# A change to a kernel

A Trainium2 kernel in raw Bass. Each change is traced through the code before it is run; then its result is given, and at the end why.

## The inputs

From the reference program:

~~~python
D_MODEL = 1024
BATCH = 1
SEQ = 128
DEPTH = 4
DEC_BATCH = 1
DEC_SEQ = 128
PAST_LEN = 128
GRID_W = 64
N_MIXERS = 3
N_A = (DEPTH + 2) // 3
N_B = (DEPTH + 1) // 3
N_C = DEPTH // 3
NORM_EPS = 1e-6
D_FF = 256 * ((8 * D_MODEL // 3 + 255) // 256)
FFN_CONV = 3
ML_D_IN = 2 * D_MODEL
ML_HEADS = 4
ML_DK = ML_D_IN // (2 * ML_HEADS)
ML_DV = ML_D_IN // ML_HEADS
ML_CONV = 3
ML_CHUNK = 128
HEAD_DIM = 64
SWA_HEADS = D_MODEL // HEAD_DIM
SWA_KV = SWA_HEADS // 4
SWA_WINDOW = 128
Q_BLOCK = 128
ROPE_BASE = 10000.0
NA_HEADS = D_MODEL // HEAD_DIM
NA_KH = 8
NA_KW = 16
NEG_INF = -1e30
kernel_name = 'hybrid_mlstm_swa_natten_diffusion_step'
~~~

The reference program's inputs, by name, type and shape:

~~~text
x_prompt: float32 [1, 128, 1024]
x_sample: float32 [1, 128, 1024]
state_mlstm_C: float32 [1, 2, 2, 4, 256, 512]
state_mlstm_n: float32 [1, 2, 2, 4, 256]
state_mlstm_m: float32 [1, 2, 2, 4]
cache_swa_k: float32 [1, 1, 4, 128, 64]
cache_swa_v: float32 [1, 1, 4, 128, 64]
cache_na_k: float32 [1, 1, 16, 128, 64]
cache_na_v: float32 [1, 1, 16, 128, 64]
c: float32 [1, 1024]
c_ctx: float32 [1024]
ada_w: float32 [4, 1024, 6144]
ada_b: float32 [4, 6144]
norm_w: float32 [4, 2, 1024]
final_norm_w: float32 [1024]
ffn_w_up: float32 [4, 1024, 5632]
ffn_conv_w: float32 [4, 3, 5632]
ffn_conv_b: float32 [4, 5632]
ffn_w_down: float32 [4, 2816, 1024]
ml_w_up: float32 [2, 1024, 4096]
ml_conv_w: float32 [2, 3, 2048]
ml_conv_b: float32 [2, 2048]
ml_w_qk: float32 [2, 2048, 2048]
ml_w_v: float32 [2, 2048, 2048]
ml_w_gate: float32 [2, 2048, 16]
ml_b_gate: float32 [2, 16]
ml_norm_w: float32 [2, 2048]
ml_skip: float32 [2, 2048]
ml_w_down: float32 [2, 2048, 1024]
swa_w_qkv: float32 [1, 1024, 1536]
swa_sink: float32 [1, 16]
swa_w_o: float32 [1, 1024, 1024]
na_w_qkv: float32 [1, 1024, 3072]
na_rpb: float32 [1, 16, 15, 31]
na_w_o: float32 [1, 1024, 1024]
~~~

## The kernel

This version passes the check below. Parts that the changes do not touch are left out, as marked.

~~~python
import math
import numpy as np
import concourse.bass as bass
import concourse.mybir as mybir
F32 = mybir.dt.float32
F32R = mybir.dt.float32r
ALU = mybir.AluOpType
ACT = mybir.ActivationFunctionType
AX_X = mybir.AxisListType.X
P = 128
D = 1024
DEPTH = 4
T = 128
NS = 2
TOK = NS * T
KD = D // P
# ... lines 17 to 19 left out
DIN = 2 * D
KI = DIN // P
# ... lines 22 to 25 left out
NH = D // HD
# ... lines 27 to 41 left out
_SMALL = [("ident", 128), ("mask_f", 128), ("mask_b", 128), ("na_mask", 128), ("ones", 1), ("cos", 64),
          ("sin", 64), ("ffn_conv_w", DEPTH * 3 * FB), ("ffn_conv_b", DEPTH * FB), ("norm_w", DEPTH * 2 * KD),
          ("ml_conv_w", 2 * 3 * KI), ("ml_conv_b", 2 * KI), ("ml_norm_w", 2 * KI), ("ml_skip", 2 * KI),
          ("n0", 2 * 16), ("m0", 2), ("b_gate", 2), ("sink", NH), ("final_w", KD), ("cond", 2 * KD), ("ada_c", 2 * KD)]
COL = {}
_at = 0
for _name, _n in _SMALL:
# ... lines 49 to 60 stand in the diff
WIDE = [r for r in range(2 * DEPTH) if r % 2 or MIXER[r // 2] == "mlstm"]
def stream_order():
    order = []
    adas = iter([("ada", i, g) for i in range(DEPTH) for g in range(ADA_TILES)
                 if (i, g // ADA_PHASE) != (COLUMN_LAYER, 1)])
    def fill(count):
        order.extend(next(adas) for _ in range(count))
# ... lines 68 to 130 left out
def chunked(w, k0, nk, c0, nc):
    return w[k0 * P:(k0 + nk) * P, c0:c0 + nc].reshape(nk, P, nc).transpose(1, 0, 2).reshape(P, nk * nc)
def unit(u, nk):
    if nk == KD and u < 4 * nk:
        half, rest = divmod(u, 2 * nk)
# ... lines 136 to 144 stand in the diff
        pair, k, rest = unit(u, w.shape[0] // P)
        o = 2 * pair + rest
        out.append(w[k * P:(k + 1) * P, o * P:(o + 1) * P])
    return np.concatenate(out, 1)
def host_tile(tile, w):
# ... lines 150 to 246 left out
def build(nc, io):
    base = (nc.sbuf_base + 63) // 64 * 64
    KB = 1024
    def sb(name, cols, dt, at, rows=P):
# ... lines 251 to 255 left out
    H = sb("H", 2 * KD * TOK, F32R, 72 * KB)
    rA, rB, rX, rT, rW = 88 * KB, 120 * KB, 152 * KB, 168 * KB, 184 * KB
    A = sb("A", 2 * KI * TOK, F32R, rA)
    A_hi, A_lo = A[:, 0:KI * TOK], A[:, KI * TOK:2 * KI * TOK]
    A_both = A[:, :].rearrange("p (e k t) -> p k e t", e=2, t=TOK)
    B = sb("B", 2 * KI * TOK, F32R, rB)
    B_hi, B_lo = B[:, 0:KI * TOK], B[:, KI * TOK:2 * KI * TOK]
    B_both = B[:, :].rearrange("p (e k t) -> p k e t", e=2, t=TOK)
    XCS = sb("XCS", KI * TOK, F32, rX)
# ... lines 265 to 277 left out
    xa = sb("xa", KD * TOK, F32, rT)
    hf = [sb(f"hf{b}", 2 * TOK, F32, rT + 8 * KB + 2 * KB * b) for b in range(2)]
# ... lines 280 to 294 left out
    wide = [sb(f"wide{b}", 2 * T, F32, rW + 4 * KB + KB * b) for b in range(2)]
# ... lines 296 to 313 left out
    bias = sb("bias", NH * T, F32, rX + 8 * KB)
    yrow = sb("yrow", NS * D, F32, rA + 8 * KB)
    at = 192 * KB
# ... lines 317 to 325 left out
    coef_b = small_sb("coef_b", KD * NS)
    coef_g = [small_sb(f"coef_g{v}", KD * NS) for v in range(2)]
# ... lines 328 to 353 left out
    ACC, UP, ADA_PS, MISC = ps[0:4], ps[4:6], ps[6], ps[7]
# ... lines 355 to 360 left out
    def v3(ap, b):
        return ap.rearrange("p (a b) -> p a b", b=b)
    def halves(u):
        return UPS[u % 3][:, :].rearrange("p (b e t) -> p b e t", e=2, t=TOK)
    def beside(t, g, e):
        return t[:, g * 1024:(g + 1) * 1024].rearrange("p (k e t) -> p k e t", e=2, t=TOK)[:, :, e]
# ... lines 367 to 373 stand in the diff
        rows_kept bc_even bc_odd arg_done e_done em_done qs_done p_done den_mm den_done qs2_done qs_hi_done qs_lo_done pt_done var_done
        root_done hn_done ht_mm hc_done kw_done cn_mm cn_evac n_mm n_evac c_landed n_landed m_done m_landed
        z_silu z_mul z_hi z_lo
        up_hi up_sum tg_done cg_half cg_done tv_done cv_half cv_done sg_done gt_done ghi_done glo_done
        cache_landed bias_landed row_a row_d row_k row_v roped tq_mm tq_a tq_d tk_mm tk_a tk_d kv_landed
        s_mm nm_done exp_done esink_in esink_done rsum_done pn_done pt_mm pt_a pt_d o_mm o_hi o_lo
        xa_done yt_mm yrow_a yrow_d y_landed""".split()
    S = {n: nc.alloc_semaphore(n) for n in names}
# ... lines 382 to 385 left out
    def split_hi(act, n, halves=(0, 1)):
# ... lines 387 to 390 left out
        for h in halves:
            m = 2 * n + h
            if m >= SPL:
                act.wait_ge(S["half_used"], m - SPL + 1)
            act.activation(spl_hi[m % SPL][:, :], raw[r % RAW][:, h * HALF:(h + 1) * HALF],
                           ACT.Copy).then_inc(S["hi_done"], 1)
    def split_lo(dve, n, halves=(0, 1)):
# ... lines 398 to 400 left out
        for h in halves:
            m = 2 * n + h
            dve.wait_ge(S["hi_done"], m + 1)
            dve.tensor_tensor(spl_lo[m % SPL][:, :], raw[r % RAW][:, h * HALF:(h + 1) * HALF],
                              spl_hi[m % SPL][:, :].bitcast(F32), ALU.subtract).then_inc(S["lo_done"], 1)
    def tile_used(eng, n):
        eng.wait_ge(S["half_used"], 2 * n + 2)
    def pair_used(eng, n0, nk, pair):
# ... lines 409 to 420 stand in the diff
    def y_columns(s, g):
        return yrow[:, s * D + g * TOK:s * D + (g + 1) * TOK]
    class Link:
        def __init__(self, eng, name):
            self.eng, self.sem, self.n = eng, S[name], 0
        def __call__(self, ins):
            ins.then_inc(self.sem, 1)
# ... lines 428 to 430 left out
    with nc.Block() as block:
        @block.sync
        def _(sp):
# ... lines 434 to 455 left out
            sp.dma_start(io["y_prompt"][0, :, 0:512], yrow[:, 0:512]).then_inc(S["y_landed"], 16)
            sp.wait_ge(S["yrow_d"], 2)
            sp.dma_start(io["y_prompt"][0, :, 512:D], yrow[:, 512:D]).then_inc(S["y_landed"], 16)
            sp.wait_ge(S["yrow_d"], 4)
# ... lines 460 to 472 stand in the diff
                            x_hi, x_lo = chunk(k0 + 4 * h + k)
                            out = bank[:, b * TOK:(b + 1) * TOK]
                            st = first and h == 0 and b == 0 and k == 0
                            en = last and h == 1 and b == 1 and k == 3
                            pe.matmul(out, w_hi, x_hi, start=st, stop=False, skip_group_check=True)
                            pe.matmul(out, w_hi, x_lo, start=False, stop=False, skip_group_check=True)
                            mm = pe.matmul(out, w_lo, x_hi, start=False, stop=en, skip_group_check=True)
                    mm.then_inc(S["half_used"], 1)
            def queries_keys(n, k0, banks):
                for h in range(2):
                    m = 2 * n + h
                    pe.wait_ge(S["lo_done"], m + 1)
                    for k in range(4):
                        kk = k0 + 4 * h + k
                        blocks = [slice(k * 256 + b * P, k * 256 + b * P + P) for b in range(2)]
                        for b, c in enumerate(blocks):
                            pe.matmul(v3(banks[b][:, :], TOK), spl_hi[m % SPL][:, c], B_both[:, kk], start=kk == 0, stop=False,
                                      skip_group_check=True)
                        for b, c in enumerate(blocks):
                            mm = pe.matmul(banks[b][:, 0:TOK], spl_lo[m % SPL][:, c], B_both[:, kk, 0], start=False,
                                           stop=kk == KI - 1, skip_group_check=True)
                    mm.then_inc(S["half_used"], 1)
            def wide_up(n, banks, norm=None):
                for h in range(2):
                    m = 2 * n + h
# ... lines 498 to 505 stand in the diff
                                      start=kk == 0, stop=False, skip_group_check=True)
                        for b, c in enumerate(blocks):
                            mm = pe.matmul(banks[:, b * 512:b * 512 + TOK], spl_lo[m % SPL][:, c],
                                           H[:, kk * 512:kk * 512 + TOK], start=False, stop=kk == KD - 1,
                                           skip_group_check=True)
                    mm.then_inc(S["half_used"], 1)
            def rows_stationary(n, chunk, first, last, free=None):
                for h in range(2):
                    m = 2 * n + h
                    pe.wait_ge(S["lo_done"], m + 1)
                    for s in range(NS):
                        if first and h == 0:
                            free(s)
                        a_hi, a_lo = chunk(h, s)
                        for a, parts in ((a_hi, (spl_hi, spl_lo)), (a_lo, (spl_hi,))):
                            for w in parts:
                                for c in range(2):
                                    st = first and h == 0 and a is a_hi and w is spl_hi
                                    en = last and h == 1 and a is a_lo
# ... lines 525 to 538 stand in the diff
                                mm = pe.matmul(banks[s][:, :], a, w[m % SPL][:, k * 512:(k + 1) * 512],
                                               start=t == h == k == 0 and a is a_hi and w is spl_hi,
                                               stop=t == h == k == 1 and a is a_lo, skip_group_check=True)
                    mm.then_inc(S["half_used"], 1)
            def project_wide(n0, t, nk, r, rows, chunk, ready):
                for h in range(2):
# ... lines 545 to 547 left out
                    for c in range(0, 8, 2):
                        pair, k, _ = unit(16 * t + 8 * h + c, nk)
                        blocks = [slice((c + o) * P, (c + o + 1) * P) for o in range(2)]
                        x_hi, x_lo = chunk(k)
                        st, en = k == 0, k == nk - 1
                        if pair < 3:
                            for o, b in enumerate(blocks):
                                bank = ps[2 * pair + o]
                                pe.matmul(v3(bank[:, :], TOK) if nk == KI else bank[:, :], spl_hi[m % SPL][:, b], rows(k),
                                          start=st, stop=False, skip_group_check=True)
                            for o, b in enumerate(blocks):
# ... lines 559 to 572 stand in the diff
                    m = 2 * (n0 + t) + h
                    pe.wait_ge(S["lo_done"], m + 1)
                    if ready is not None:
                        ready(2 * t + h)
                    for c in range(8):
# ... lines 578 to 585 stand in the diff
                    mm.then_inc(S["half_used"], 1)
            def ada(i, g):
                phase, k = divmod(g, ADA_PHASE)
                r = POS["ada", i, g]
                if k == 0 and i + phase:
                    pe.wait_ge(S["modT_done"], mod_index(i, phase))
                landed(pe, r)
                for j in range(4):
                    mm = pe.matmul(ADA_PS[32 * j:32 * j + ADA_M, 0:ADA_N], cond_wide[:, k * ADA_M:(k + 1) * ADA_M],
                                   raw[r % RAW][:, j * ADA_N:(j + 1) * ADA_N], start=k == 0, stop=k == ADA_PHASE - 1,
                                   skip_group_check=True)
                mm.then_inc(S["ada_used"], 1)
            adas = iter(ADAS)
            def fill(count):
                for _ in range(count):
                    _, i, g = next(adas)
                    ada(i, g)
# ... lines 603 to 614 left out
            def square_sums(q):
                pe.wait_ge(S["sqa_done"], 3 * (q + 1))
                for s in range(NS):
                    pe.matmul(MISC[:, s:s + 1], sqa[:, s * T:(s + 1) * T], sc("ones"), start=s == 0, stop=False,
                              skip_group_check=True)
                for c in range(2):
                    pe.wait_ge(S["sq_done"], 5 * q + 4 + c)
                    for s in range(NS):
                        mm = pe.matmul(MISC[:, s:s + 1], sq[1][:, c * TOK + s * T:c * TOK + (s + 1) * T], sc("ones"),
                                       start=False, stop=c == 1, skip_group_check=True)
                mm.then_inc(S["ssq_mm"], 1)
            def roots(q):
                pe.wait_ge(S["rstd_done"], q + 1)
                for s in range(NS):
                    mm = pe.matmul(MISC[:, TOK + s * T:TOK + (s + 1) * T], rstd[:, s:s + 1].to_broadcast([P, P]), ident,
# ... lines 630 to 636 stand in the diff
                    normalisers()
                if late:
                    state(1, MH - 1, range(2))
                if q:
                    fill(before)
# ... lines 642 to 649 left out
            def mlstm(i):
# ... lines 651 to 659 left out
                for k in range(KI):
                    w_hi, w_lo = wg_hi[:, 16 * k:16 * k + 16], wg_lo[:, 16 * k:16 * k + 16]
# ... lines 662 to 672 left out
                for b in range(2):
                    for hs in range(4 * b, 4 * b + 4):
# ... lines 675 to 677 left out
                        for c in range(2):
                            mm = pe.matmul(ACC[b][:, (hs % 4) * T:(hs % 4 + 1) * T], col(K, 2 * h + c, s),
                                           col(Q, 2 * h + c, s), start=hs % 4 == 0 and c == 0, stop=c == 1,
                                           skip_group_check=True)
# ... lines 682 to 731 left out
            def denominators(j, h):
# ... lines 733 to 737 left out
                pe.matmul(UP[0][:, :], sc("ones").to_broadcast([P, P]), Pw[h % 2][:, :], start=True, stop=False,
                          skip_group_check=True)
# ... lines 740 to 746 left out
            def values(i, j, h):
# ... lines 748 to 754 left out
                for d in range(2):
# ... lines 756 to 762 left out
                    mm.then_inc(S["half_used"], 1)
# ... lines 764 to 789 left out
            def attention(i):
                a = i - 1
                nb = 4 if a == 0 else 8
                A, B = (ACC[0], ACC[1]), (UP[1], MISC)
# ... lines 794 to 844 left out
                def values(u):
# ... lines 846 to 852 left out
                    for pair in range(2):
                        for src in range(1 + s):
                            for e in range(2):
# ... lines 856 to 861 left out
                                mm = pe.matmul(UP[0][HD * e:HD * e + HD, pair * T:(pair + 1) * T], vals, PTa[s][:, o:o + T],
                                               start=pair == 0 and src == 0, stop=src == s, skip_group_check=True)
                    mm.then_inc(S["o_mm"], 1)
                def output_half(h):
                    pe.wait_ge(S["o_lo"], 8 * a + 4)
# ... lines 867 to 873 stand in the diff
                    pe.wait_ge(S["cache_landed"], 16)
                    keys(0)
                    pe.wait_ge(S["row_k"], 2)
                    pe.wait_ge(S["row_v"], 2)
                    half_rows(("q", i, 1, 0), A)
# ... lines 879 to 916 left out
                    output_half(1)
                    weights(7)
                    values(6)
                    fill(2)
                    values(7)
# ... lines 922 to 928 stand in the diff
                    half_rows(("qkv", i, 2, 0, 0), A)
                    pe.wait_ge(S["row_a"], 4)
                    pe.wait_ge(S["row_d"], 4)
                    pe.wait_ge(S["cache_landed"], 32)
                    pe.wait_ge(S["tq_a"], 3)
# ... lines 934 to 1039 left out
            for g in range(4):
                if g == 3:
                    square_sums(2 * DEPTH)
                if g < 2:
                    pe.wait_ge(S["x_done"], 5 * (2 * DEPTH - 1) + 3)
# ... lines 1045 to 1052 left out
        def _(act):
            def copy(out, in_, sem, scale=1.0):
                act.activation(out, in_, ACT.Copy, scale=scale).then_inc(S[sem], 1)
            def square(q, pair):
                if pair % 2 == 0 and 3 * q + pair > 0:
                    act.wait_ge(S["sqa_done"], 3 * q + pair - 1)
                elif pair == 1 and q:
                    act.wait_ge(S["ssq_mm"], q)
                elif pair == 3:
                    act.wait_ge(S["sqa_done"], 3 * q + 1)
                parts = 2 if pair == 3 else 1
                for c in range(parts):
                    if q == 0:
                        act.wait_ge(S["x_loaded"], 16)
                    else:
                        act.wait_ge(S["x_done"], 5 * (q - 1) + pair + c + 1)
                    o = slice(c * 512 // parts, (c + 1) * 512 // parts)
                    act.activation(sq[pair % 2][:, o], x[:, pair * 512 + o.start:pair * 512 + o.stop], ACT.Square
                                   ).then_inc(S["sq_done"], 1)
            def norm(q):
                late = q == 2 * DEPTH - 1
                if q in (1, 2 * DEPTH - 1):
                    normalisers(q // (2 * DEPTH - 1))
# ... lines 1076 to 1083 stand in the diff
                for t in range(begin, count):
                    split_hi(act, n0 + t + 1)
                    for pair in ends_pair(nk, t - 1):
                        square(q, pair)
                square(q, 3)
            def splits(n0, count):
# ... lines 1090 to 1093 left out
            def mlstm(i):
# ... lines 1095 to 1121 left out
                for g in range(4):
                    split_hi(act, n0 + 2 * g + 1)
                    if g == 0:
                        act.wait_ge(S["gates_mm"], j + 1)
                        act.activation(g16[0:16, :], MISC[0:16, 0:TOK], ACT.Identity,
                                       bias=sc("b_gate", j, rows=16)).then_inc(S["g16_done"], 1)
# ... lines 1128 to 1132 left out
                    if g == 1:
# ... lines 1134 to 1136 left out
                        act.activation(gA[0:36, :], gA[0:36, :], ACT.Ln, bias=1.0).then_inc(S["row_act"], 1)
                    if g == 3:
                        act.wait_ge(S["row_dve"], ROW_DVE * j + ROW_G)
                        act.activation(RBW[0:36, :], RB[0:36, T:TOK], ACT.Exp,
                                       bias=sc("m0", j, rows=36)).then_inc(S["row_act"], 1)
# ... lines 1142 to 1178 left out
                def z_silu(t):
                    tile_used(act, INDEX["ml_z", i, t])
                    act.wait_ge(S["z_mul"], 8 * j + t + 1)
                    act.activation(t1[t % 2][:, :], UP[t % 2][:, :], ACT.Silu).then_inc(S["z_silu"], 1)
# ... lines 1183 to 1234 left out
            def exps(j, h):
                q = 4 * j + h
                act.wait_ge(S["arg_done"], 2 * q + 2)
                for d in range(2):
                    for s in range(NS):
                        o = (2 * d + s) * T
                        act.activation(E[h % 2][:, o:o + T], E[h % 2][:, o:o + T], ACT.Exp,
                                       bias=ccol[:, 36 * s + 32 * d + h:36 * s + 32 * d + h + 1]
# ... lines 1243 to 1256 left out
            def state(j, h, parts=range(4)):
# ... lines 1258 to 1260 left out
                for e in parts:
                    act.wait_ge(S["cn_mm"], 4 * q + e + 1)
                    copy(c_stage[:, e * DV:(e + 1) * DV], ACC[2 + e % 2][:, :], "cn_evac")
                    if e == 3:
                        act.wait_ge(S["cn_evac"], 4 * q + 4)
                        for d in range(2):
                            act.dma_start(io["new_C"][0, j, d, h].rearrange("(c p) v -> p c v", p=P),
                                          v3(c_stage[:, d * HALF:(d + 1) * HALF], DV)).then_inc(S["c_landed"], 16)
# ... lines 1269 to 1277 left out
            def attention(i):
# ... lines 1279 to 1356 left out
                else:
                    act.dma_start(bias[:, :], io["rpb"]).then_inc(S["bias_landed"], 16)
# ... lines 1359 to 1459 left out
            act.activation(cond[:, :], sc("cond", 0, 2 * KD), ACT.Silu).then_inc(S["cond_silu"], 1)
# ... lines 1461 to 1486 left out
            act.wait_ge(S["rstd_done"], 2 * DEPTH + 1)
# ... lines 1488 to 1494 left out
            for name, count in (("y_landed", 4), ("c_landed", 16), ("n_landed", 8), ("m_landed", 4), ("kv_landed", 4)):
                act.wait_ge(S[name], 16 * count)
        @block.vector
        def _(dve):
            link = Link(dve, "dve_link")
            row = Link(dve, "row_dve")
            def copy_mod(i, phase):
                dve.wait_ge(S["ada_used"], INDEX["ada", i, ADA_PHASE * (phase + 1) - 1] + 1)
                dve.wait_ge(S["adab_landed"], 16 * (i + 1))
                dve.tensor_tensor(mod_b[:, :], ADA_PS[:, :], ada_b[:, phase * ADA_N:(phase + 1) * ADA_N],
                                  ALU.add).then_inc(S["modb_done"], 1)
            def mod_columns(i, phase):
# ... lines 1507 to 1509 left out
                for n, coef in enumerate(coef_g if phase == 1 else (coef_b, coef_a)):
                    view = ADA_PS[:, :].rearrange("p (b n j r) -> p n j b r", b=4, n=2, j=2)[:, n, :, :, 0:NS]
                    ins = dve.tensor_copy(coef[:, :].rearrange("p (j b s) -> p j b s", j=2, b=4), view)
                ins.then_inc(S["modT_done"], 1)
# ... lines 1514 to 1518 left out
            def scaled(pair, last):
                o = slice(pair * 512, (pair + 1) * 512)
                co = slice(4 * pair, 4 * pair + 4)
                link.wait()
                ins = dve.tensor_tensor(v3(xa[:, o], T), v3(x[:, o], T), coef_a[:, co].unsqueeze(2).to_broadcast([P, 4, T]),
                                        ALU.mult)
                if last:
# ... lines 1526 to 1532 stand in the diff
                        for c in range(4):
                            k, s = divmod(4 * pair + c, NS)
                            o = slice(k * TOK + s * T, k * TOK + (s + 1) * T)
                            ins = dve.scalar_tensor_tensor(x[:, o], ps[k][:, e * TOK + s * T:e * TOK + (s + 1) * T],
                                                           coef_g[r % 2][:, NS * k + s:NS * k + s + 1], x[:, o],
                                                           ALU.mult, ALU.add)
                        ins.then_inc(S[("x_half", "x_done")[e]], 1)
                        if e == 0:
# ... lines 1541 to 1555 stand in the diff
                dve.tensor_scalar(var[:, :], MISC[:, 0:NS], 1.0, D * EPS, ALU.mult, ALU.add).then_inc(S["xvar_done"], 1)
                dve.wait_ge(S["rbc_mm"], q + 1)
            def normal(out, src, g):
                return dve.tensor_tensor(v3(out, TOK), v3(src[:, g * 512:(g + 1) * 512], TOK),
                                         MISC[:, TOK:2 * TOK].unsqueeze(1).to_broadcast([P, 2, TOK]), ALU.mult)
            def norm(q):
# ... lines 1562 to 1573 stand in the diff
                        ins = dve.tensor_tensor(v3(hf[g % 2][:, :], T), v3(xa[:, g * 512:(g + 1) * 512], T),
                                                coef_a[:, 4 * g:4 * g + 4].unsqueeze(2).to_broadcast([P, 4, T]), ALU.mult)
                    ins.then_inc(S["hm_done"], 1)
                    if q == 0 and g == 1:
                        split_lo(dve, 0)
# ... lines 1579 to 1592 left out
            def project(n0, count, nk, r, begin=0, columns=None, dots_of=None):
                for t in range(begin, count):
                    split_lo(dve, n0 + t + 1)
                    if t == begin and columns is not None:
                        columns()
# ... lines 1598 to 1606 stand in the diff
            def side_taps(dst, bank, blk, before, after, half_sem, half_base, done_sem):
                views = []
                for b in range(2):
                    o = slice(b * TOK, (b + 1) * TOK)
                    views.append((v3(dst[:, o], T), v3(bank[:, o], T)))
                for b, (d, p) in enumerate(views):
                    dve.scalar_tensor_tensor(d[:, :, 1:T], p[:, :, 0:T - 1], small[:, before + blk + b:before + blk + b + 1],
                                             d[:, :, 1:T], ALU.mult, ALU.add).then_inc(S[half_sem], 1)
                dve.wait_ge(S[half_sem], half_base)
                for b, (d, p) in enumerate(views):
                    ins = dve.scalar_tensor_tensor(d[:, :, 0:T - 1], p[:, :, 1:T],
                                                   small[:, after + blk + b:after + blk + b + 1],
                                                   d[:, :, 0:T - 1], ALU.mult, ALU.add)
                ins.then_inc(S[done_sem], 1)
            def part(t, base_):
                return t[:, base_ * 512:(base_ + 1) * 512]
            def mlstm(i):
# ... lines 1624 to 1626 left out
                def xc_lo(t):
                    dve.wait_ge(S["xc_hi"], 8 * j + t + 1)
                    dve.tensor_tensor(part(B_lo, t), ow[t % 2][:, :], part(B_hi, t).bitcast(F32),
                                      ALU.subtract).then_inc(S["xc_lo"], 1)
                for t in range(8):
# ... lines 1632 to 1635 left out
                    dve.tensor_tensor(part(A_lo, t), UP[t % 2][:, :], part(A_hi, t).bitcast(F32),
                                      ALU.subtract).then_inc(S["xm_lo"], 1)
# ... lines 1638 to 1641 left out
                    if t == 1:
                        dve.wait_ge(S["wg_hi_done"], j + 1)
                        dve.tensor_tensor(wg_lo[:, :], wg_raw[:, :], wg_hi[:, :].bitcast(F32),
                                          ALU.subtract).then_inc(S["wg_done"], 1)
                xc_lo(7)
                def with_low(dst, g, done, scale):
                    for b in range(2):
                        o = slice(g * 512 + b * TOK, g * 512 + (b + 1) * TOK)
                        dve.wait_ge(S["qk_evac"], 16 * j + 2 * done + b + 1)
                        dve.scalar_tensor_tensor(dst[:, o], ACC[g % 2 * 2 + b][:, TOK:2 * TOK], scale, dst[:, o], ALU.mult,
                                                 ALU.add).then_inc(S["qk_sum"], 1)
                n0 = INDEX["ml_qk", i, 0, 0]
                for g in range(4):
# ... lines 1655 to 1664 left out
                    if g == 2:
# ... lines 1666 to 1691 left out
                        for r0, last in ((0, TOK + T - 1), (32, TOK)):
                            dve.tensor_scalar(m_out[r0:r0 + MH, :], RB[r0:r0 + MH, last:last + 1], -1.0, None,
                                              ALU.mult).then_inc(S["m_done"], 1)
# ... lines 1695 to 1723 left out
                def z_mul(t):
                    dve.wait_ge(S["hc_done"], 4 * j + t // 2 + 1)
                    dve.wait_ge(S["z_silu"], 2 + 8 * j + t + 1)
                    dve.tensor_tensor(part(XCS, t), part(XCS, t), t1[t % 2][:, :], ALU.mult).then_inc(S["z_mul"], 1)
                def z_lo(t):
                    dve.wait_ge(S["z_hi"], 8 * j + t + 1)
                    dve.tensor_tensor(part(A_lo, t), part(XCS, t), part(A_hi, t).bitcast(F32),
                                      ALU.subtract).then_inc(S["z_lo"], 1)
# ... lines 1732 to 1771 left out
            def arguments(j, h):
                q = 4 * j + h
                dve.wait_ge(S[("bc_even", "bc_odd")[h % 2]], 48 * (q // 2 + 1))
                for d, mask in enumerate(("mask_f", "mask_b")):
                    rows = v3(E[h % 2][:, d * TOK:(d + 1) * TOK], T)
                    dve.tensor_tensor(rows, rows, sc(mask, 0, T).unsqueeze(1).to_broadcast([P, NS, T]),
                                      ALU.add).then_inc(S["arg_done"], 1)
                for d in range(2):
                    ins = dve.tensor_tensor(state_queries(h, d), state_queries(h, 1),
                                            wide[h % 2][:, d * T:(d + 1) * T].unsqueeze(1).to_broadcast([P, 2, T]), ALU.mult)
                ins.then_inc(S["qs_done"], 1)
# ... lines 1783 to 1793 left out
            def scaled_queries(j, h):
                q = 4 * j + h
                dve.wait_ge(S["den_done"], q + 1)
                for d in range(2):
                    ins = dve.tensor_tensor(state_queries(h, d), state_queries(h, d),
                                            den[h % 2][:, d * TOK + T:(d + 1) * TOK].unsqueeze(1).to_broadcast([P, 2, T]),
                                            ALU.mult)
                ins.then_inc(S["qs2_done"], 1)
            def queries(j, h):
                q = 4 * j + h
                dve.wait_ge(S["qs_hi_done"], q + 1)
                dve.tensor_tensor(qs_lo[:, :], Q[:, 2 * h * TOK:(2 * h + 2) * TOK], qs_hi[:, :].bitcast(F32),
                                  ALU.subtract).then_inc(S["qs_lo_done"], 1)
            def head(i, j, h):
# ... lines 1808 to 1813 left out
                for s in range(NS):
                    ins = dve.bn_aggr(mv[:, 2 * s:2 * s + 2], bn[:, 6 * s:6 * s + 6])
                ins.then_inc(S["var_done"], 1)
                dve.wait_ge(S["root_done"], q + 1)
                dve.wait_ge(S["var_done"], q + 1)
                for s in range(NS):
                    dve.tensor_scalar(hn[:, s * DV:(s + 1) * DV], ACC[s][:, :], mv[:, 2 * s:2 * s + 1],
                                      rstd[:, s:s + 1], ALU.subtract, ALU.mult).then_inc(S["hn_done"], 1)
            def head_columns(j, h):
                q = 4 * j + h
                dve.wait_ge(S["ht_mm"], q + 1)
                for f in range(4):
                    k = 4 * h + f
                    o = slice(k * TOK, (k + 1) * TOK)
                    ins = dve.scalar_tensor_tensor(XCS[:, o], ACC[2 + f // 2][:, (f % 2) * TOK:(f % 2 + 1) * TOK],
                                                   sc("ml_norm_w", j * KI + k), XCS[:, o], ALU.mult, ALU.add)
                ins.then_inc(S["hc_done"], 1)
            def rope(t, c0, count):
                if count:
                    dve.wait_ge(S["roped"], count)
# ... lines 1834 to 1845 left out
            def attention(i):
# ... lines 1847 to 1859 left out
                def maxima(u):
# ... lines 1861 to 1878 left out
                    if a == 0:
# ... lines 1880 to 1882 left out
                        dve.tensor_tensor(esink[:, :], nm[:, :], nsink[:, 4 * g:4 * g + 4],
                                          ALU.subtract).then_inc(S["esink_in"], 1)
                    else:
                        dve.tensor_scalar(nm[:, :], mx[:, :], -1.0 if s else -HD ** -0.5, None,
                                          ALU.mult).then_inc(S["nm_done"], 1)
# ... lines 1888 to 1900 left out
                def attended(u):
                    g, s = u // 2, u % 2
                    dve.wait_ge(S["o_hi"], 8 * a + u + 1)
                    dve.tensor_tensor(out_pairs(O_lo, g, s), v3(UP[0][:, 0:TOK], T), out_pairs(O_hi, g, s).bitcast(F32),
                                      ALU.subtract).then_inc(S["o_lo"], 1)
# ... lines 1906 to 2024 left out
            def ffn(i):
                n0 = INDEX["ffn_up", i, 0]
                w0 = COL["ffn_conv_w"] + 3 * i * FB
                def gated_lo(j):
                    dve.wait_ge(S["ghi_done"], NJ * i + j + 1)
                    dve.tensor_tensor(beside(G, j, 1), v3(gt[j % 2][:, :], TOK), beside(G, j, 0).bitcast(F32),
                                      ALU.subtract).then_inc(S["glo_done"], 1)
                def sum_up(u):
# ... lines 2033 to 2035 left out
                    dve.tensor_tensor(t, halves(u)[:, :, 1], t, ALU.add).then_inc(S["up_sum"], 1)
                    split_lo(dve, n0 + u + 2, (1,))
                split_lo(dve, n0 + 1)
                for j in range(NJ):
# ... lines 2040 to 2058 left out
                    dve.tensor_tensor(gt[j % 2][:, :], sg[j % 2][:, :], tv[j % 2][:, :], ALU.mult).then_inc(S["gt_done"], 1)
# ... lines 2060 to 2085 left out
            dve.wait_ge(S["ssq_mm"], 2 * DEPTH + 1)
            dve.tensor_scalar(var[:, :], MISC[:, 0:NS], 1.0, D * EPS, ALU.mult, ALU.add).then_inc(S["xvar_done"], 1)
            dve.wait_ge(S["rstd_done"], 2 * DEPTH + 1)
            for s in range(NS):
                for g in range(2, 4):
                    dve.wait_ge(S["yt_mm"], g + 1)
                    dve.tensor_scalar(y_columns(s, g), ROWS[g][:, s * TOK:(s + 1) * TOK], rstd[:, s:s + 1], None,
                                      ALU.mult).then_inc(S["yrow_d"], 1)
        @block.gpsimd
        def _(pool):
# ... lines 2096 to 2104 left out
            def square_total(q):
                done = 3 * q
                for k in range(3):
                    pool.wait_ge(S["sq_done"], 5 * q + (2, 3, 3)[k])
                    if k:
                        pool.wait_ge(S["sqa_done"], done + k)
                    elif q:
                        pool.wait_ge(S["ssq_mm"], q)
                    out, a, b = ((sqa[:, :], sq[0][:, :], sq[1][:, :]), (sqa[:, :], sqa[:, :], sq[0][:, :]),
                                 (sqa[:, 0:TOK], sqa[:, 0:TOK], sqa[:, TOK:2 * TOK]))[k]
                    pool.tensor_tensor(out, a, b, ALU.add).then_inc(S["sqa_done"], 1)
            def norm(q, shift=True):
# ... lines 2117 to 2124 stand in the diff
            for i in range(DEPTH):
                norm(2 * i)
                if MIXER[i] == "mlstm":
                    j = ML_INDEX[i]
                    for t in range(8):
# ... lines 2130 to 2132 left out
                        pool.tensor_tensor(v3(XCS[:, t * 512:(t + 1) * 512], TOK), v3(ow[t % 2][:, :], TOK),
                                           skip.unsqueeze(2).to_broadcast([P, 2, TOK]),
                                           ALU.mult).then_inc(S["xcs_done"], 1)
                    for h in range(MH):
# ... lines 2137 to 2141 left out
                        pool.tensor_tensor(v3(Pw[h % 2][:, :], TOK), v3(E[h % 2][:, :], TOK),
                                           weights.to_broadcast([P, 2, TOK]), ALU.mult).then_inc(S["p_done"], 1)
# ... lines 2144 to 2147 left out
                        pool.tensor_tensor(PT[:, h * TOK:(h + 1) * TOK], Pw[h % 2][:, 0:TOK], Pw[h % 2][:, TOK:2 * TOK],
                                           ALU.add).then_inc(S["pt_done"], 1)
# ... lines 2150 to 2157 left out
                else:
                    for u in range(8):
# ... lines 2160 to 2162 left out
                        pool.tensor_tensor(ev, ev, rsum[:, :].unsqueeze(2).to_broadcast([P, 4, width]),
                                           ALU.mult).then_inc(S["pn_done"], 1)
# ... lines 2165 to 2183 left out
~~~

## The check

Each version is built for the chip and then run in the instruction-level simulator with its race detector on. The run must end, and the outputs must be finite and agree with the reference within bounds. A version can fail by a data race, a semaphore race, a deadlock, NaN or inf, wrong values, a read of memory that it has not written, or a refusal by the build. The simulator fills memory that was never written with NaN and refuses most reads of bytes that still belong to an earlier tile.

## Change 1, to the kernel above

~~~diff
--- before.py
+++ after.py
@@ -49,12 +49,12 @@
     COL[_name] = _at
     _at += _n
 NSMALL = _at
-NORM_FILL = {0: (0, 0, 2), **{q: (1, 1, 3) for q in range(1, 2 * DEPTH - 1)}, 1: (0, 1, 4)}
+NORM_FILL = {0: (0, 0, 2, 0), **{q: (1, 1, 2, 1) for q in range(1, 2 * DEPTH - 1)}, 1: (0, 1, 3, 1)}
 CONV_FILL = {0: 3, 3: 2}
 V_FILL = 1
 HEAD_FILL = {0: [2, 3, 3, 2], 3: [0, 0, 0, 0]}
 FFN_FILL = {2: 1, 3: 1, 4: 1}
-NO_FILL = (0, 0, 0)
+NO_FILL = (0, 0, 0, 0)
 COLUMN_LAYER = 3
 COLUMN_AT = {0: (1, 3, 5, 6, 8), 1: (1, 3, 5, 6, 8), 2: (1, 3, 5, 6, 8, 9)}
 COLUMN_UNITS = [(i, t) for i, at in COLUMN_AT.items() for t in at]
@@ -136,9 +136,13 @@
         pair, rest = divmod(rest, nk)
         return pair, half * nk // 2 + rest // 2, rest % 2
     pair, rest = divmod(u, 2 * nk)
+    if pair == 3:
+        return pair, rest % nk, rest // nk
     return pair, rest // 2, rest % 2
 def pair_end(pair, nk):
     return 1 + max(u for u in range(8 * nk) if unit(u, nk)[0] == pair)
+def block_end(nk):
+    return 7 * nk
 def units(w, t):
     out = []
     for u in range(16 * t, 16 * t + 16):
@@ -367,7 +371,7 @@
     names = """raw0 raw1 raw2 raw3 hi_done lo_done half_used
         loads x_loaded cond_silu cond_zero cond_done ada_used dot_done column0 column1 condr_landed condr_silu condr_kept conda_landed misc_init
         adab_landed modb_done modT_mm modT_done
-        sq_done sqa_done ssq_mm xvar_done pool_chain rstd_done rbc_mm hm_done hf_done hhi_done h_done x_done x_half dve_link
+        sq_done sqa_done ssq_mm xvar_done pool_chain rstd_done rbc_mm hm_first hm_done hf_done hfirst_hi hhi_done h_first h_done x_done x_half dve_link
         xm_hi xm_lo t1_done conv_half conv_done xc_done xc_hi xc_lo xcs_done
         wg_landed wg_hi_done wg_done gates_mm g16_done rows_landed row_dve row_act c_mm
         qk_evac qk_sum st_mm st_evac v_evac_a v_evac_d
@@ -409,12 +413,20 @@
         eng.wait_ge(S["half_used"], 2 * n0 + -(-pair_end(pair, nk) // 8))
     def ends_pair(nk, t):
         return [p for p in range(4) if -(-pair_end(p, nk) // 16) == t + 1]
+    def last_bank(nk, o):
+        return (ACC[3], UP[0])[o] if nk == KD else ACC[o]
     def o_column(k):
         g = k // 2
         return 512 * (2 * (g % 2) + g // 2) + TOK * (k % 2)
     def out_pairs(t, g, s):
         o = o_column(2 * g)
         return t[:, o:o + 2 * TOK].rearrange("p (a s t) -> p a s t", s=2, t=T)[:, :, s, :]
+    def first_block(c, e):
+        k, s = divmod(c, NS)
+        o = k * 2 * TOK + e * TOK + s * T
+        return H[:, o:o + T]
+    def chunks(q, g):
+        return 4 * q + g + 1 - q
     def state_queries(h, d=None):
         t = Q[:, 2 * h * TOK:(2 * h + 2) * TOK].rearrange("p (c d t) -> p c d t", c=2, d=2)
         return t if d is None else t[:, :, d, :]
@@ -460,13 +472,22 @@
             sp.dma_start(io["y_sample"][0, :, 512:D], yrow[:, D + 512:2 * D]).then_inc(S["y_landed"], 16)
         @block.tensor
         def _(pe):
+            def chunk_ready(q, k):
+                if q and k == 0:
+                    pe.wait_ge(S["h_first"], q)
+                elif q and k == 1:
+                    pe.wait_ge(S["h_done"], 4 * q + 1)
+                elif k % 2 == 0:
+                    if k == 2:
+                        fill(NORM_FILL.get(q, NO_FILL)[3])
+                    pe.wait_ge(S["h_done"], 4 * q + k // 2 + 1)
             def weights_stationary(n, chunk, k0, bank, first, last, norm=None):
                 for h in range(2):
                     m = 2 * n + h
                     pe.wait_ge(S["lo_done"], m + 1)
                     for k in range(4):
-                        if norm is not None and k % 2 == 0:
-                            pe.wait_ge(S["h_done"], 4 * norm + 2 * h + k // 2 + 1)
+                        if norm is not None:
+                            chunk_ready(norm, 4 * h + k)
                         for b in range(2):
                             c = slice(k * 256 + b * P, k * 256 + b * P + P)
                             w_hi, w_lo = spl_hi[m % SPL][:, c], spl_lo[m % SPL][:, c]
@@ -498,8 +519,8 @@
                     pe.wait_ge(S["lo_done"], m + 1)
                     for k in range(4):
                         kk = 4 * h + k
-                        if norm is not None and k % 2 == 0:
-                            pe.wait_ge(S["h_done"], 4 * norm + 2 * h + k // 2 + 1)
+                        if norm is not None:
+                            chunk_ready(norm, kk)
                         blocks = [slice(k * 256 + b * P, k * 256 + b * P + P) for b in range(2)]
                         for b, c in enumerate(blocks):
                             pe.matmul(banks[:, b * 512:(b + 1) * 512], spl_hi[m % SPL][:, c], H[:, kk * 512:(kk + 1) * 512],
@@ -525,14 +546,14 @@
                                     mm = pe.matmul(ACC[2 * s + c][:, :], a, w[m % SPL][:, c * 512:(c + 1) * 512], start=st,
                                                    stop=en, skip_group_check=True)
                     mm.then_inc(S["half_used"], 1)
-            def half_rows(tile, banks, h_base=None):
+            def half_rows(tile, banks, norm=None):
                 t = tile[-1]
                 for h in range(2):
                     m = 2 * INDEX[tile] + h
                     pe.wait_ge(S["lo_done"], m + 1)
-                    if h_base is not None:
-                        pe.wait_ge(S["h_done"], h_base + 2 * t + h + 1)
                     for k in range(2):
+                        if norm is not None:
+                            chunk_ready(norm, 4 * t + 2 * h + k)
                         for s in range(NS):
                             a_hi, a_lo = both_of(H)(4 * t + 2 * h + k, s)
                             for a, w in ((a_hi, spl_hi), (a_hi, spl_lo), (a_lo, spl_hi)):
@@ -559,14 +580,16 @@
                                 mm = pe.matmul(ps[2 * pair + o][:, 0:TOK], spl_lo[m % SPL][:, b], x_hi, start=False, stop=en,
                                                skip_group_check=True)
                             continue
-                        if k == 0:
-                            pe.wait_ge(S["x_done"], 5 * r + 1)
-                        for o, b in enumerate(blocks):
-                            out = ACC[0][:, o * TOK:(o + 1) * TOK]
+                        for b, e in zip(blocks, (c, c + 1)):
+                            _, k, o = unit(16 * t + 8 * h + e, nk)
+                            x_hi, x_lo = chunk(k)
+                            if k == o == 0:
+                                pe.wait_ge(S["x_done"], 5 * r + 1)
+                            out = last_bank(nk, o)[:, 0:TOK]
                             w_hi, w_lo = spl_hi[m % SPL][:, b], spl_lo[m % SPL][:, b]
-                            pe.matmul(out, w_hi, x_hi, start=st and o == 0, stop=False, skip_group_check=True)
+                            pe.matmul(out, w_hi, x_hi, start=k == 0, stop=False, skip_group_check=True)
                             pe.matmul(out, w_hi, x_lo, start=False, stop=False, skip_group_check=True)
-                            mm = pe.matmul(out, w_lo, x_hi, start=False, stop=en and o == 1, skip_group_check=True)
+                            mm = pe.matmul(out, w_lo, x_hi, start=False, stop=k == nk - 1, skip_group_check=True)
                     mm.then_inc(S["half_used"], 1)
             def project(n0, t, nk, chunk, ready=None, halves=(0, 1)):
                 for h in halves:
@@ -578,8 +601,8 @@
                         pair, k, o = unit(16 * t + 8 * h + c, nk)
                         w_hi, w_lo = (w[m % SPL][:, c * P:(c + 1) * P] for w in (spl_hi, spl_lo))
                         x_hi, x_lo = chunk(k)
-                        out = ACC[pair][:, o * TOK:(o + 1) * TOK]
-                        st, en = k == 0 and o == 0, k == nk - 1 and o == 1
+                        out = ACC[pair][:, o * TOK:(o + 1) * TOK] if pair < 3 else last_bank(nk, o)[:, 0:TOK]
+                        st, en = k == 0 and (o == 0 or pair == 3), k == nk - 1 and (o == 1 or pair == 3)
                         pe.matmul(out, w_hi, x_hi, start=st, stop=False, skip_group_check=True)
                         pe.matmul(out, w_hi, x_lo, start=False, stop=False, skip_group_check=True)
                         mm = pe.matmul(out, w_lo, x_hi, start=False, stop=en, skip_group_check=True)
@@ -630,7 +653,7 @@
                                    start=s == 0, stop=s == 1, skip_group_check=True)
                 mm.then_inc(S["rbc_mm"], 1)
             def norm(q):
-                before, between, after = NORM_FILL.get(q, NO_FILL)
+                before, between, after, _ = NORM_FILL.get(q, NO_FILL)
                 late = q == 2 * DEPTH - 1
                 if q in (1, 2 * DEPTH - 1):
                     pe.wait_ge(S["x_done"], 5 * (q - 1) + 3)
@@ -867,7 +890,7 @@
                     project(o0, 0, KD, attended, halves=(h,))
                 if a == 0:
                     for t in range(2):
-                        half_rows(("kv", i, t), A, 8 * i)
+                        half_rows(("kv", i, t), A, 2 * i)
                     for t in range(2):
                         half_rows(("q", i, 0, t), B)
                     pe.wait_ge(S["roped"], 1)
@@ -922,7 +945,7 @@
                     fill(1)
                 else:
                     for t in range(2):
-                        half_rows(("qkv", i, 0, 0, t), A, 8 * i)
+                        half_rows(("qkv", i, 0, 0, t), A, 2 * i)
                     for t in range(2):
                         half_rows(("qkv", i, 1, 0, t), B)
                     queries(0, (ACC[2], ACC[3]), 3)
@@ -1076,8 +1099,15 @@
                 if late:
                     state(1, MH - 1, range(3))
                 for g in range(4):
-                    act.wait_ge(S["hf_done"], 4 * q + g + 1)
-                    copy(beside(H, g, 0), v3(hf[g % 2][:, :], TOK), "hhi_done")
+                    if q and g == 0:
+                        for c in range(4):
+                            if c % 2 == 0:
+                                act.wait_ge(S["hm_first"], 2 * (q - 1) + c // 2 + 1)
+                            act.activation(first_block(c, 0), hf[0][:, c * T:(c + 1) * T], ACT.Identity,
+                                           bias=coef_b[:, c:c + 1]).then_inc(S["hfirst_hi"], 1)
+                    else:
+                        act.wait_ge(S["hf_done"], chunks(q, g))
+                        copy(beside(H, g, 0), v3(hf[g % 2][:, :], TOK), "hhi_done")
                     if late and g == 1:
                         state(1, MH - 1, range(3, 4))
             def project(n0, count, nk, q, begin=0):
@@ -1526,7 +1556,7 @@
                     ins.then_inc(S["xa_done"], 1)
                 else:
                     link(ins)
-            def residual(r, pair):
+            def residual(r, pair, block=None):
                 wide = WIDE.index(r) if r in WIDE else None
                 if wide is not None and pair < 3:
                     for e in range(2):
@@ -1541,15 +1571,17 @@
                             dve.wait_ge(S["x_half"], 3 * wide + pair + 1)
                     dve.wait_ge(S["x_done"], 5 * r + pair + 1)
                     return
-                bank = ACC[0] if wide is not None else ACC[pair]
-                for c in range(4):
+                for c in range(4) if block is None else range(2 * block, 2 * block + 2):
+                    bank = ACC[pair] if block is None else last_bank(KI if wide is not None else KD, block)
                     o = slice(pair * 512 + c * T, pair * 512 + (c + 1) * T)
                     g = 4 * pair + c
-                    ins = dve.scalar_tensor_tensor(x[:, o], bank[:, c * T:(c + 1) * T], coef_g[r % 2][:, g:g + 1], x[:, o],
+                    at = c if block is None else c % 2
+                    ins = dve.scalar_tensor_tensor(x[:, o], bank[:, at * T:(at + 1) * T], coef_g[r % 2][:, g:g + 1], x[:, o],
                                                    ALU.mult, ALU.add)
                     if c == 3 or pair == 3 and c == 1:
                         ins.then_inc(S["x_done"], 1)
-                dve.wait_ge(S["x_done"], 5 * r + pair + 1 + pair // 3)
+                if block != 0:
+                    dve.wait_ge(S["x_done"], 5 * r + pair + 1 + pair // 3)
             def inverse_rms(q):
                 link.wait()
                 dve.wait_ge(S["ssq_mm"], q + 1)
@@ -1562,12 +1594,25 @@
                 if q:
                     inverse_rms(q)
                 def h_lo(g):
-                    dve.wait_ge(S["hhi_done"], 4 * q + g + 1)
+                    if q and g == 0:
+                        for k in range(2):
+                            dve.wait_ge(S["hfirst_hi"], 4 * (q - 1) + 2 * k + 2)
+                            for c in range(2 * k, 2 * k + 2):
+                                ins = dve.scalar_tensor_tensor(first_block(c, 1), hf[0][:, c * T:(c + 1) * T], coef_b[:, c:c + 1],
+                                                               first_block(c, 0).bitcast(F32), ALU.add, ALU.subtract)
+                            ins.then_inc(S[("h_first", "h_done")[k]], 1)
+                        return
+                    dve.wait_ge(S["hhi_done"], chunks(q, g))
                     dve.tensor_tensor(beside(H, g, 1), v3(hf[g % 2][:, :], TOK), beside(H, g, 0).bitcast(F32),
                                       ALU.subtract).then_inc(S["h_done"], 1)
                 for g in range(4):
                     if g >= 2:
                         dve.wait_ge(S["h_done"], 4 * q + g - 1)
+                    if q and g == 0:
+                        for k in range(2):
+                            o = slice(k * TOK, (k + 1) * TOK)
+                            dve.tensor_tensor(hf[0][:, o], xa[:, o], MISC[:, TOK:2 * TOK], ALU.mult).then_inc(S["hm_first"], 1)
+                        continue
                     if q:
                         ins = normal(hf[g % 2][:, :], xa, g)
                     else:
@@ -1598,9 +1643,18 @@
                     if (dots_of, t) in COLUMN_UNITS:
                         dot(dots_of, COLUMN_UNITS.index((dots_of, t)))
                     for pair in ends_pair(nk, t):
+                        if pair == 3:
+                            continue
                         pair_used(dve, n0, nk, pair)
                         residual(r, pair)
                         scaled(pair, r == 2 * DEPTH - 1)
+                    if -(-block_end(nk) // 16) == t + 1:
+                        dve.wait_ge(S["half_used"], 2 * n0 + -(-block_end(nk) // 8))
+                        residual(r, 3, 0)
+                    if t + 1 == count:
+                        pair_used(dve, n0, nk, 3)
+                        residual(r, 3, 1)
+                        scaled(3, r == 2 * DEPTH - 1)
             def splits(n0, count):
                 for t in range(count):
                     split_lo(dve, n0 + t + 1)
@@ -2117,8 +2171,8 @@
                 square_total(q)
                 pool.wait_ge(S["xvar_done"], q + 1)
                 pool.tensor_tensor(rstd[:, :], var[:, :], half_pow[:, :], ALU.pow).then_inc(S["rstd_done"], 1)
-                for g in range(4 if shift else 0):
-                    pool.wait_ge(S["hm_done"], 4 * q + g + 1)
+                for g in range(1 if q else 0, 4 if shift else 0):
+                    pool.wait_ge(S["hm_done"], chunks(q, g))
                     t = v3(hf[g % 2][:, :], T)
                     pool.tensor_tensor(t, t, coef_b[:, 4 * g:4 * g + 4].unsqueeze(2).to_broadcast([P, 4, T]),
                                        ALU.add).then_inc(S["hf_done"], 1)
~~~

### Trace

1. The hunks, in order.
- NORM_FILL tuples grow to four entries; NO_FILL follows.
- `unit` makes pair 3 block-major; `block_end` is new.
- Three semaphores are added: `hm_first`, `hfirst_hi`, `h_first`.
- Helpers `last_bank`, `first_block` and `chunks` are added.
- PE: `chunk_ready` is used in `weights_stationary`, `wide_up` and `half_rows`.
- PE: pair 3 goes to ACC[0]/ACC[1] when nk is not 8, and to ACC[3]/UP[0] when nk is 8.
- PE: `norm` unpacks four values, and the `half_rows` callers pass 2*i.
- ACT: group 0 of H hi is made by Identity with a bias from coef_b.
- DVE: `residual` takes a block, the norm has a separate group 0, and `project` splits pair 3.
- Pool: the shift skips group 0 for q>0, with waits through `chunks`.

2. Unit order. For nk=8, pair 3 is u=48..63: u=48..55 give o=0, k=0..7, and u=56..63 give o=1. For nk=16 it is u=96..127, with the block boundary at 112. For nk=22 it is u=132..175, with the boundary at 154. Host packing calls the same `unit` with `o = 2 * pair + rest`, so the weights follow. In `project_wide`, c steps by 2 and 132 and 154 are even, so no step straddles a pair. The new `zip(blocks, (c, c + 1))` recomputes k and o for each unit and fetches `chunk(k)` again. This closes.

3. Accumulation flags. In the wide path `start=k == 0` occurs once per block, on `w_hi, x_hi`, and each block has its own bank. The Trainium skill's PSUM page says a first matmul clears the bits of the whole 2 KiB bank, but ACC[0] and ACC[1] are different banks. `project` uses `k == 0 and (o == 0 or pair == 3)` with ACC[3] and UP[0], also distinct. Stops fall at k=nk-1 in both paths.

4. Are the wide banks free before pair 3? Pair 0 used ps[0] and ps[1]. The residual reads `ps[k]` for k=0,1 and increments `x_done` to 5r+1 after e=1. PE waits `x_done >= 5r+1` at `k == o == 0`, before either block, so ACC[1] is covered by the same wait. Closed.

5. Is UP[0] free in the narrow case? `values` writes UP[0], and the hi and lo evacuations read it. Tile 0 uses only k=0..3 of pairs 0 and 1. Tile 1 is u=16..31 and needs k=4..7, hence the second half of O, whose lo parts come from `attended` reading UP[0]. `attended` waits `o_hi`, so both readers have read UP[0] by then. Tile 3 follows tile 1 on PE. The wait for the last units is in omitted lines, but the O data cannot exist without these reads.

6. DVE counts. `block_end`: nk=8 gives 56, so t=3 and 7 halves; nk=16 gives 112, so t=6 and 14 halves; nk=22 gives 154, so t=9 and 20 halves. Pair 2 ends at t=2, 5 and 8, so the order pair 2, block 0, block 1 holds. Block 0 increments at c==1 (5r+4) and block 1 at c==3 (5r+5), and the final wait is 5r+3+2 = 5r+5. ACT's `square(q, 3)` waits 5(q-1)+4 and +5 for matching 256-column parts. Block 0 is read from ACC[0] or ACC[3] while PE fills ACC[1] or UP[0]; the banks differ, so no collision arises. `at = c % 2` picks columns 0..255.

7. Could the earlier block-0 wait deadlock? For nk=16 at t=6, DVE has already split tile 7, then waits for tile 6 to be used. PE needs lo of tile 6 (done) and `x_done` 5r+1 (done at t=1). It closes. For nk=22 the wait of 20 halves at t=9 needs only tile 9.

8. Norm group 0, q=1. DVE writes hf[0] columns 0..255 and then 256..511, and `hm_first` becomes 1, 2. ACT waits 1 at c=0 and 2 at c=2, and raises `hfirst_hi` to 4. DVE `h_lo(0)` waits 2 and 4, then raises `h_first` to 1 and `h_done` to 5. For q=6: `hm_first` 11 and 12, `hfirst_hi` 22 and 24, `h_first` 6. All match. `h_done` still gains four per norm.

9. `chunks(q, g)` = 3q+g+1. q=0 yields 1..4; q=1, g=1 yields 5; q=1, g=3 yields 7; q=2, g=1 yields 8. The counters hm_done, hf_done and hhi_done gain 4 once and then 3 per norm. The `continue` skips `hm_done` for group 0 and pool starts at 1. The final norm with shift false gives an empty range.

10. Values. `first_block(c, e)` = 512k+256e+128s equals `beside(H, 0, e)`. coef_b column c is k*NS+s, the same order pool used. ACT gives hf+b rounded, and DVE gives (hf+b)-hi. One PSUM input appears in the hm multiply, none in h_lo, and the pointer scalars are [P,1]. Legal.

11. Who orders coef_b for its new readers? It is written by DVE before `hm_first`, and ACT waits `hm_first`. The Trainium skill's Vector page warns that the DRAIN after every DVE op is no fence for a same-engine read-after-write; here DVE reads coef_b only after `hfirst_hi`, which ACT raised after `hm_first`, so a semaphore chain exists. Overwrite protection in `mod_columns` lies in omitted lines. An hf_done count there in the old numbering would be a fault, but none is printed.

12. Reuse of hf[0] by g=2: DVE waits `h_done >= 4q+1`, the second half of `h_lo(0)`, which follows all four ACT reads. Pool no longer touches group 0. Closed.

13. PE readiness. k=0 waits h_first q, k=1 waits 4q+1, and k=2,4,6 wait 4q+2, +3, +4. At q=0, k=0 falls to the even branch with 1. `half_rows` maps 4t+2h+k over 0..7, and 2*i is the correct q since 8*i was 4q.

14. The fill at k=2. Totals: (1,1,3) becomes 1+1+2+1, (0,1,4) becomes 0+1+3+1, and q=0 stays 2. The ada writes ps[6], outside the open groups' banks. It is issued after `h_done` 4q+1, and no printed DVE line before that waits on the moved ada. If a caller of `wide_up` passed norm for more than the first tile, the fill would repeat; the `wide_up` call sites are omitted. The stream order is omitted too, but the sums agree.

15. Does another PE user write ACC[1] while block 1 is pending? `normalisers` and the final rows g<2 wait for `x_done` +3, the release of pair 2's banks ps[4] and ps[5], which suggests those banks. `state` uses ACC[2] and ACC[3]. The bank of ROWS[2] is omitted, so this stays open without evidence of a clash.

16. Weighing: every printed count, bank and value closes. The riskiest new access is block 1 in ACC[1] (wide) and UP[0] (narrow); the first is closed by `x_done >= 5r+1`, the second by the dependence of O on the UP[0] reads. The remaining doubt is in the omitted ROWS banks and the omitted callers. The forecast is a pass.

Verdict before the run: it passes the check (chance of passing: 77 in 100).

### Result

The version passed the check. It also gave the right result on a Trainium2 chip.

## Why change 1 passed

A near version failed with a data race:

~~~text
PsumBankConflict: PSUM bank conflict (core 0): DVE READ(ps0) and the earlier PE WRITE(ps0) both use PSUM bank 0, partitions 0-31, and nothing orders them: the earlier instruction is PE instruction #2237 and engine DVE is only synchronized with PE instructions through #2218.
Prior Instruction I-3423 :  PE Matmult out=[dt.float32@ps0_set+256:[[1024, 128], [1, 256]]] in=[dt.float32r@A_63_set+1536:[[8192, 128], [1, 256]], dt.float32r@spl_hi2_55_set+768:[[1024, 128], [1, 128]]] start_tensor_calc=False stop_tensor_calc=False tile_size=(128, 128) tile_position=(0, 0) 
[cut]
~~~

From that version to this one:

~~~diff
--- before.py
+++ after.py
@@ -414,4 +414,6 @@
     def ends_pair(nk, t):
         return [p for p in range(4) if -(-pair_end(p, nk) // 16) == t + 1]
+    def last_bank(nk, o):
+        return (ACC[3], UP[0])[o] if nk == KD else ACC[o]
     def o_column(k):
         g = k // 2
@@ -584,9 +586,9 @@
                             if k == o == 0:
                                 pe.wait_ge(S["x_done"], 5 * r + 1)
-                            out = ACC[0][:, o * TOK:(o + 1) * TOK]
+                            out = last_bank(nk, o)[:, 0:TOK]
                             w_hi, w_lo = spl_hi[m % SPL][:, b], spl_lo[m % SPL][:, b]
-                            pe.matmul(out, w_hi, x_hi, start=k == o == 0, stop=False, skip_group_check=True)
+                            pe.matmul(out, w_hi, x_hi, start=k == 0, stop=False, skip_group_check=True)
                             pe.matmul(out, w_hi, x_lo, start=False, stop=False, skip_group_check=True)
-                            mm = pe.matmul(out, w_lo, x_hi, start=False, stop=k == nk - 1 and o == 1, skip_group_check=True)
+                            mm = pe.matmul(out, w_lo, x_hi, start=False, stop=k == nk - 1, skip_group_check=True)
                     mm.then_inc(S["half_used"], 1)
             def project(n0, t, nk, chunk, ready=None, halves=(0, 1)):
@@ -600,6 +602,6 @@
                         w_hi, w_lo = (w[m % SPL][:, c * P:(c + 1) * P] for w in (spl_hi, spl_lo))
                         x_hi, x_lo = chunk(k)
-                        out = ACC[pair][:, o * TOK:(o + 1) * TOK]
-                        st, en = k == 0 and o == 0, k == nk - 1 and o == 1
+                        out = ACC[pair][:, o * TOK:(o + 1) * TOK] if pair < 3 else last_bank(nk, o)[:, 0:TOK]
+                        st, en = k == 0 and (o == 0 or pair == 3), k == nk - 1 and (o == 1 or pair == 3)
                         pe.matmul(out, w_hi, x_hi, start=st, stop=False, skip_group_check=True)
                         pe.matmul(out, w_hi, x_lo, start=False, stop=False, skip_group_check=True)
@@ -1570,9 +1572,10 @@
                     dve.wait_ge(S["x_done"], 5 * r + pair + 1)
                     return
-                bank = ACC[0] if wide is not None else ACC[pair]
                 for c in range(4) if block is None else range(2 * block, 2 * block + 2):
+                    bank = ACC[pair] if block is None else last_bank(KI if wide is not None else KD, block)
                     o = slice(pair * 512 + c * T, pair * 512 + (c + 1) * T)
                     g = 4 * pair + c
-                    ins = dve.scalar_tensor_tensor(x[:, o], bank[:, c * T:(c + 1) * T], coef_g[r % 2][:, g:g + 1], x[:, o],
+                    at = c if block is None else c % 2
+                    ins = dve.scalar_tensor_tensor(x[:, o], bank[:, at * T:(at + 1) * T], coef_g[r % 2][:, g:g + 1], x[:, o],
                                                    ALU.mult, ALU.add)
                     if c == 3 or pair == 3 and c == 1:
~~~

The place most likely to break is the split pair 3. DVE now reads block 0 while PE may still be writing block 1. For nk=16, DVE waits for 14 halves and calls `residual(r, 3, 0)`, while PE may be in tile 7.

`return (ACC[3], UP[0])[o] if nk == KD else ACC[o]` gives each block its own bank. `start=k == 0` opens a separate group in each. Pair 3's first write to either wide bank follows `pe.wait_ge(S["x_done"], 5 * r + 1)`, by which time `residual` has read ps[0] and ps[1].

The near version wrote `ACC[0][:, o * TOK:(o + 1) * TOK]`. Its message shows DVE reading ps0 beside PE instruction #2237, which writes `ps0_set+256`, 256 columns: block 1. A at offset 1536 and spl_hi at 768 fit chunk 6, likely tile 7 of an nk=16 projection. DVE was synchronized only through #2218, likely the end of block 0. Disjoint columns did not help. The deciding rule, in the message and in the Trainium skill's PSUM page, goes by bank and 32-partition quadrant, not by address.

The trace in hindsight. Step 6 decided it: block 0 is read while PE fills "ACC[1] or UP[0]; the banks differ"; steps 3 and 4 support it. Step 12 is false in "Pool no longer touches group 0": `range(1 if q else 0, 4 if shift else 0)` still starts at 0 for q=0; its ordering argument for q>0 stands. Steps 5 (the second-half wait before tile 1), 11 (when `mod_columns` runs), 14 (the open banks of `wide_up`, and its callers) and 15 (ROWS) rest on left-out lines. The pass settles those doubts for the checker, and the chip run gave the right result. The recounted halves 7, 14 and 20, the fill totals 5, 5 and 2, and the semaphore values hold.

To carry over. When an accumulator is split so that one part is evacuated while TensorE still writes the other, check that the parts lie in different PSUM banks, each with its own start flag, and that earlier readers of both banks are waited for.
